# A change to a kernel

A Trainium2 kernel in raw Bass. Each change is traced through the code before it is run; then its result is given, and at the end why.

## The inputs

From the reference program:

~~~python
D_MODEL = 1024
BATCH = 1
SEQ = 512
DEPTH = 2
N_MIXERS = 2
N_A_LAYERS = (DEPTH + 1) // 2
N_B_LAYERS = DEPTH // 2
GDN_HEADS = 8
GDN_DK = 128
GDN_DV = 128
GDN_CONV = 4
GDN_CHUNK = 64
GDN_HK = GDN_HEADS * GDN_DK
GDN_HV = GDN_HEADS * GDN_DV
GDN_IN = 2 * GDN_HK + 2 * GDN_HV + 2 * GDN_HEADS
GDN_CONV_CH = 2 * GDN_HK + GDN_HV
DSW_GROUPS = ((128, 1), (512, 4), (2048, 16))
DSW_N_GROUPS = len(DSW_GROUPS)
DSW_HEADS = 8
DSW_DH = 64
DSW_HG = DSW_HEADS * DSW_DH
DSW_IN = 3 * DSW_N_GROUPS * DSW_HG
REL_BUCKETS = 32
REL_MAX_DIST = 2048
REL_HEADS = DSW_N_GROUPS * DSW_HEADS
FFN_HIDDEN = -(-8 * D_MODEL // (3 * 256)) * 256
RMS_EPS = 1e-6
HEAD_DIM = 64
ROPE_THETA = 10000.0
NORM_EPS = 1e-6
NEG = -1e30
BRANCH_W = D_MODEL // 2
N_BRANCH = 4
NSA_HEADS = BRANCH_W // HEAD_DIM
NSA_KV = 2
NSA_R = NSA_HEADS // NSA_KV
CMP_LEN = 32
CMP_STRIDE = 16
CMP_HIDDEN = 256
SEL_LEN = 64
SEL_TOPK = 16
NSA_WINDOW = 512
SEL_Q_CHUNK = 32
FORCE_BONUS = 1e3
SWA_KV = 2
Q_BLOCK = 128
def setup_inputs(seed=0):
    out = dict(first_inputs(seed))
    for name, value in second_inputs(seed + 1).items():
        if name != "x":
            out[name + "_2"] = value
    return out
def setup_inputs(seed=0):
    import zlib
    import numpy as np
    out = dict(_drawn_inputs(seed))
    spreads = {}
    factors = {'norm_mix': 2.973,
     'gdn_out_norm': 4.472,
     'dsw_q_norm': 27.738,
     'dsw_k_norm': 21.986,
     'swa_sinks_2': 200.0,
     'conv_b_2': 200.0,
     'conv_ln_b_2': 200.0,
     'ffn_conv_b_2': 69.671,
     'norm_ffn': 6.61,
     'rel_bias': 3.225,
     'norm_mix_pre_2': 4.893,
     'norm_mix_post_2': 28.946,
     'norm_ffn_pre_2': 13.969,
     'norm_ffn_post_2': 28.574,
     'nsa_cmp_pos_2': 60.165,
     'conv_ln_g_2': 64.0,
     'pool_scale_2': 11.294,
     'nsa_cmp_w1_2': 2.726}
    for name, (base, spread) in spreads.items():
        noise = np.random.default_rng([zlib.crc32(name.encode()), seed]).standard_normal(out[name].shape)
        drawn = base * np.exp(spread * noise) if base else spread * noise
        out[name] = jnp.asarray(drawn.astype(out[name].dtype))
    for name, factor in factors.items():
        out[name] = (out[name] * factor).astype(out[name].dtype)
    return out
~~~

## The kernel

This version passes the check below. Parts that the changes do not touch are left out, as marked.

~~~python
import math
from contextlib import ExitStack, contextmanager
import numpy as np
import concourse.bass as bass
from concourse import mybir
from concourse.alu_op_type import AluOpType as ALU
F32 = mybir.dt.float32
ACT = mybir.ActivationFunctionType
LOG_AND_EXP, GELU, SILU = 6, 11, 18
NEG_TOP = -3.0e38
AX = mybir.AxisListType
ds = bass.ds
P = 128
S = 512
D = 1024
KT = D // P
TT = S // P
# ... lines 18 to 20 left out
GH, GDK, GCONV, GC = 8, 128, 4, 128
# ... lines 22 to 24 left out
LEVELS = 7
HC = GC // 2
# ... lines 27 to 44 left out
    scaled = np.log(d / np.float32(exact)) / np.float32(math.log(2048 / exact))
    large = exact + (scaled * np.float32(BUCKETS - exact)).astype(np.int32)
    return np.where(dist < exact, dist, np.minimum(large, BUCKETS - 1))
def constant_tables():
    p = np.arange(P)
    row, col = p[:, None], p[None, :]
# ... lines 51 to 54 left out
    levels = []
    near, far = row % HC, col[:, :HC]
# ... lines 57 to 102 left out
    def __init__(self, engine, sem, base=0):
        self.engine, self.sem, self.base, self.n = engine, sem, base, 0
# ... lines 105 to 108 left out
class Core:
    def __init__(self, nc, ctx, ins, out):
# ... lines 111 to 116 left out
        self.kept = nc.dram_tensor("residual", (P, KT, S), F32, kind="Internal").ap()
        self.first_weights = ctx.enter_context(nc.semaphore("first_window_weights"))
        sb = lambda name, shape: ctx.enter_context(nc.sbuf_tensor(name, shape, F32))
# ... lines 120 to 125 left out
        self.cond = sb("cond", [P, KT])
        self.halves_added = sb("halves_added", [P, 16])
        self.gains = sb("modulated_gains", [P, DEPTH * 2 * KT])
        self.ident = sb("ident", [P, P])
# ... lines 130 to 135 left out
        self.ps = ctx.enter_context(nc.psum_tensor("psum", [P, 8, 512], F32))
# ... lines 137 to 147 left out
        bank, used = self.banks[self.turn], self.banks[1 - self.turn]
# ... lines 149 to 158 left out
def stream_weights(sp, c, steps, loads, loaded, done, first=0, ahead=0):
# ... lines 160 to 164 left out
def multiply_steps(pe, c, steps, dmas, loaded, done, freed, tiles, kt, weights, moving, ready=None, ready_from=0,
                   first=0, landed=0):
# ... lines 167 to 184 left out
def set_up(c, ring, w_ab, resets, scalars):
    nc, ins = c.nc, c.ins
    rows = []
    def vectors(name, ap, half=None):
# ... lines 189 to 203 left out
    loads, at = [], 0
# ... lines 205 to 221 left out
    with c.stage(x_rows=[P, TT, D]) as (block, sems, x_rows):
        (cond_loaded, vecs_loaded, cleared, turned, copied, cond_ready, squared, rooted) = sems[:8]
# ... lines 224 to 226 left out
        row, cond_rows = x_rows[:, 0, 0:512], c.slots[0][0:KT, 2 * D:2 * D + P]
# ... lines 228 to 319 left out
ADA_REST = ADA_TILES - ADA_FIRST
ADA_ROWS = 4
ADA_LATE = ADA_REST - ADA_ROWS
class Modulation:
    WIDE, CENTRE = P // 2, P // 2 - 1
    def __init__(self, c, sems, rows=5, columns=7):
        self.c, self.rows, self.columns = c, rows, columns
        self.spaced, self.multiplied, self.kept, self.turned, self.biased = sems
# ... lines 328 to 368 left out
    def __init__(self, c, sems, diagonal, gain, shift=None, bank=0):
        self.c, self.diagonal, self.gain, self.shift, self.bank = c, diagonal, gain, shift, bank
        self.diagonal_ready, self.spread, self.scaled, self.ready = sems
# ... lines 372 to 395 left out
class RowStats:
    LAST = KT - 2
    def __init__(self, c, sems, square, total, bank):
        self.c, self.square, self.total, self.bank = c, square, total, bank
# ... lines 400 to 423 left out
        c, of = self.c, self.c.ps[:, self.bank, :]
        act.wait_ge(self.spread, 1)
        c.nc.scalar.activation(of, of, ACT.Ln, bias=c.eps[:, :], scale=1.0 / D).then_inc(self.rooted, 1)
        act.wait_ge(self.rooted, 1)
        c.nc.scalar.activation(of, of, ACT.Exp, scale=-0.5).then_inc(self.rooted, 1)
# ... lines 429 to 441 left out
        self.loaded, self.done, self.freed, self.before = loaded, done, freed, before
        self.first = before.get("first", 0)
# ... lines 444 to 446 left out
    def sync(self, sp, ahead=0):
# ... lines 448 to 498 left out
class SevenProducts:
    BLOCKS = 4
# ... lines 501 to 503 left out
    HALF = S // 2
    KH = FT // 2
    CHUNKS = ((0, 4), (4, 4), (8, 3))
# ... lines 507 to 512 left out
        self.before = 0
# ... lines 514 to 516 left out
    def operand(self, hidden, name, k):
        at = {"b11": 0, "b21": 0, "b22": 1, "t3": 1}
        if name in at:
            far = name in ("b21", "b22")
# ... lines 521 to 526 left out
    def sync(self, sp, load_in, load_out, ahead=False):
# ... lines 528 to 576 left out
        c, nc, at = self.c, self.c.nc, slice(q * self.HALF, (q + 1) * self.HALF)
# ... lines 578 to 622 left out
        def products(s, bank, hidden, k0, kc, begin, end, folds, first=False):
# ... lines 624 to 696 left out
    def sum_hidden(self, dve, i):
        nc = self.c.nc
        near, far = self.hidden[:, ds(i, 1), :], self.hidden[:, ds(i + self.KH, 1), :]
# ... lines 700 to 709 left out
    def combine(self, dve, n, bank, half, full, c1, c2):
# ... lines 711 to 713 left out
        near, far = slice(0, self.HALF), slice(self.HALF, S)
# ... lines 715 to 744 left out
class LayerAhead:
    HALVES = 2 * ADA_FIRST
    def __init__(self, c, ctx, layer, tile, scratch):
        sb = lambda name, shape: ctx.enter_context(c.nc.sbuf_tensor(name, shape, F32))
        self.c, self.layer, self.scratch = c, layer, scratch
        self.tile = tile.rearrange("p (h k) n -> p h k n", h=2)
        self.scaled = sb("tile_rows", [P, ADA_FIRST, S])
# ... lines 752 to 756 left out
        self.half_loaded = (near_loaded, far_loaded)
# ... lines 758 to 788 left out
    def scale_rows(self, dve, q, u, part):
        c, nc = self.c, self.c.nc
        to = self.scaled[:, ds(q, 1), :]
        if part == 0:
            dve.wait_ge(self.half_loaded[u], q * 16 + 16)
        for at in (2 * part, 2 * part + 1):
            k = 4 * u + at
            row, col = self.tile[:, u, at:at + 1, :], c.cond[:, k:k + 1]
# ... lines 797 to 804 left out
    def sum_tiles(self, pe):
        c, nc = self.c, self.c.nc
        pe.wait_ge(self.link, KT * ADA_FIRST)
        for j in range(ADA_FIRST):
            for t in range(4):
                last = nc.tensor.matmul(c.ps[:, 2, 4 * j + t:4 * j + t + 1], self.scaled[:, j, t * P:(t + 1) * P], c.ones[:, 0:1],
                                        start=True, stop=True)
        last.then_inc(self.summed, 1)
    def add_bias(self, dve):
        c, nc, n = self.c, self.c.nc, 4 * ADA_FIRST
        at, b = 4 * ADA_TILES * self.layer, c.column("b_ada") + 4 * ADA_TILES * self.layer
# ... lines 816 to 819 left out
def swiglu(c, layer, ahead=None):
    nc = c.nc
    w_in, w_out = c.ins["w_ffn_in"][layer, :, :], c.ins["w_ffn_out"][layer, :, :]
    with c.nc.sbuf_tensor(f"ffn_hidden{layer}", [P, FT, S], F32) as hidden:
# ... lines 824 to 911 left out
                def tiles(i, q=None, u=None, first=0):
                    for s in range(first, 2):
                        ffn.combine_in(dve, i, s, gate[:, s, :], up[:, s, :])
                        if q is not None:
                            ahead.scale_rows(dve, q, u, s)
                        dve.wait_ge(ffn.combined, i * 8 + (4 * s + 12))
                        dve.wait_ge(gated, i * 2 + (s + 1))
                        nc.vector.tensor_tensor(hidden[:, ds(i + s * ffn.KH, 1), :], up[:, s, :], gate[:, s, :], ALU.mult
                                                ).then_inc(ffn.multiplied, 1)
                    ffn.sum_hidden(dve, i)
# ... lines 922 to 948 left out
def write_out(c):
    nc = c.nc
    with c.stage(x_rows=[P, TT, D]) as (block, sems, x_rows):
        turned, copied, stored = sems[:3]
# ... lines 953 to 971 left out
def gdn_rows(c, layer, decay_rows, decay_cols, ring, w_ab, resets, scalars):
    nc = c.nc
    G, E, B = range(3)
    with c.stage(stacked=[P, S], work=[GH, 4, S], root=[P, S]) as (block, sems, stacked, work, root):
# ... lines 976 to 980 left out
        row = ring[1][:, 0, :]
# ... lines 982 to 1039 left out
        def _(dve):
# ... lines 1041 to 1058 left out
            dve.wait_ge(turned, 1)
# ... lines 1060 to 1070 left out
class HeadProducts(SevenProducts):
# ... lines 1072 to 1084 left out
        nc, b, at = self.c.nc, lambda j: self.block(self.c.slots[pair], j), n * 8 + 4 * pair
# ... lines 1086 to 1100 left out
    def multiply(self, pe, n, pair, which, first=False):
        c, nc, at = self.c, self.c.nc, n * 8 + 4 * pair
# ... lines 1103 to 1129 left out
    def put(self, to, at, x, y):
        self.c.nc.vector.tensor_tensor(to[..., at], x, y, ALU.add).then_inc(self.combined, 1)
    def combine_early(self, dve, n, pair, c1, c2):
        nc, p, at, step = self.c.nc, self.product, n * 8 + 4 * pair, n * 2 + pair
        u2, u3, u4 = (self.work[:, j, :] for j in range(3))
        near = slice(0, self.HALF)
# ... lines 1136 to 1144 left out
    def combine_late(self, dve, n, pair, c1, c2):
        nc, p, at, step = self.c.nc, self.product, n * 8 + 4 * pair, n * 2 + pair
        u2, u3, u4 = (self.work[:, j, :] for j in range(3))
        far = slice(self.HALF, S)
# ... lines 1149 to 1153 left out
def gdn_heads(c, st, decay_rows, decay_cols):
    nc = c.nc
    G, E, B = range(3)
    with c.stage(two_qkv=[P, 2, 3, S], root=[P, 2, S], picks=[GH, 2, P], hot=[GH, GH], chunkmask=[P, P]) as (
# ... lines 1158 to 1234 left out
        def _(act):
# ... lines 1236 to 1246 left out
            def begin(n, s):
                filter_tile(n, s, 0)
                filter_tile(n, s, 1)
                nc.scalar.activation(picks[:, s, :], c.ones[0:GH, :], ACT.Copy, scale=hot[:, ds(n, 1)]).then_inc(picked, 1)
# ... lines 1251 to 1255 left out
            def head(n, s, follow):
# ... lines 1257 to 1270 left out
                nc.scalar.activation(st["qd"][:, ds(n, 1), :], c.ps[:, 6, :].unsqueeze(1), ACT.Exp).then_inc(grown_ready, 1)
                act.wait_ge(grown_ready, n + 1)
                nc.scalar.activation(st["ends"][:, ds(n, 1), :], st["qd"][:, ds(n, 1), GC - 1:S:GC], ACT.Copy).then_inc(ends_ready, 1)
# ... lines 1274 to 1284 left out
        def _(dve):
            cw = c.column("gdn_conv")
            dve.sem_inc(freed, 2)
# ... lines 1288 to 1303 left out
            def head(n, s, follow):
# ... lines 1305 to 1322 left out
                nc.vector.tensor_tensor(st["qd"][:, ds(n, 1), :], st["qd"][:, ds(n, 1), :], qkv[:, 0:1, :], ALU.mult).then_inc(q_decayed, 1)
# ... lines 1324 to 1326 left out
                link.do(nc.vector.tensor_tensor(decay, decay,
                                                chunkmask[:, :].unsqueeze(1).to_broadcast([P, TT, P]), ALU.mult))
# ... lines 1329 to 1331 left out
                for t in range(TT):
                    at = slice(t * P, (t + 1) * P)
                    nc.vector.tensor_scalar(st["kbg"][:, ds(n, 1), at], c.ps[:, 5, at], decay_cols[:, t, ds(n + 2 * GH, 1)], None, ALU.mult)
                    nc.vector.tensor_scalar(st["kd"][:, ds(n, 1), at], c.ps[:, 5, at], decay_cols[:, t, ds(n + 3 * GH, 1)], None, ALU.mult)
                dve.wait_ge(v_turned, n + 1)
                for t in range(TT):
                    at = slice(t * P, (t + 1) * P)
                    nc.vector.tensor_scalar(st["vb"][:, ds(n, 1), at], c.ps[:, 6, at], decay_cols[:, t, ds(n + 1 * GH, 1)], None, ALU.mult)
                if follow:
                    seven.combine_early(dve, n + 1, 1, raw[2], z(n + 1))
                    seven.combine_late(dve, n + 1, 1, raw[2], z(n + 1))
                dve.wait_ge(products, n + 1)
# ... lines 1344 to 1350 stand in the diff
            seven.sum_inputs(dve, None)
            seven.combine_early(dve, 0, 0, raw[0], raw[1])
            seven.combine_late(dve, 0, 0, raw[0], raw[1])
            convolve(0, 0, (0, 1))
# ... lines 1355 to 1361 left out
def gdn_core(c, layer, st, tu, uu):
    nc = c.nc
    HALF = GH // 2
    nw, og = st["lt"], st["qd"]
    with c.stage(levels=[P, LEVELS, HC], masked=[P, 2, S], pairs=[P, 2, S], inner=[P, 2, S], scaled=[P, ADA_LATE, S],
                 stats=[P, 3, GH]) as (block, sems, levels, masked, pairs, inner, scaled, stats):
# ... lines 1368 to 1376 stand in the diff
        stats_of_x = RowStats(c, sems[30:34], pairs, normed[:, 0, :], FFN_BANK)
        state = masked[:, :, :].rearrange("p a (h d) -> p (a h) d", d=P)
        v_new = inner[:, :, :].rearrange("p a (h d) -> p (a h) d", d=P)
# ... lines 1380 to 1385 stand in the diff
        pair_of = [pairs[:, b // 2, (b % 2) * W:(b % 2 + 1) * W] for b in range(4)]
# ... lines 1387 to 1393 stand in the diff
        def _(sp):
            sp.dma_start(levels[:, :, :], c.const("levels").rearrange("p (l n) -> p l n", l=LEVELS)).then_inc(consts, 16)
            sp.dma_start(c.x[:, :, :], c.kept).then_inc(x_back, 16)
            for j in range(ADA_LATE):
                for half in range(2):
                    if j:
                        sp.wait_ge(taken, 2 * (j - 1) + half + 1)
                    sp.dma_start(tile[:, half, :, :], columns(c.ins["w_ada"][0, :, :], (ADA_FIRST + ADA_ROWS + j) * 512, 512)
                                 [:, half * (KT // 2):(half + 1) * (KT // 2), :]).then_inc(half_loaded[half], 16)
            sp.wait_ge(taken, 2 * ADA_LATE)
            sp.wait_ge(x_done, (LAST + 1) * GH)
            sp.wait_ge(next_cleared, 1)
            first_ffn_weights(c, sp, layer)
            out.sync(sp)
        @block.gpsimd
# ... lines 1409 to 1415 stand in the diff
                j = i * GH + h
                if j >= 4:
                    pool.wait_ge(x_done, j - 3)
                nc.gpsimd.tensor_tensor(tiles(mask_of[h % 4]), lower[:, h, :, 0:HC],
                                        levels[:, i + 1:i + 2, :].to_broadcast([P, TT, HC]), ALU.mult).then_inc(mask_ready, 1)
            pool.sem_inc(next_cleared, 1)
            pool.wait_ge(consts, 16)
            for h in range(PAIRS_AHEAD):
                pair(h)
            for h in range(GH):
                mask(0, h)
                if h + PAIRS_AHEAD < GH:
                    pair(h + PAIRS_AHEAD)
            for i in range(1, LAST):
                for h in range(GH):
# ... lines 1431 to 1436 stand in the diff
            keep_busy(c, pe, 0, CORE_BUSY)
# ... lines 1438 to 1447 stand in the diff
                if i < LAST:
                    pe.wait_ge(mask_ready, j + 1)
                if i == 0:
                    pe.wait_ge(t_begun, h + 1)
                else:
                    pe.wait_ge(tu_ready, j - GH + 1)
                if j >= 2:
# ... lines 1455 to 1484 stand in the diff
                    at = slice(t * P, (t + 1) * P)
# ... lines 1486 to 1492 stand in the diff
                                                start=True, stop=True)
                last.then_inc(ada_summed, 1)
            turn(0)
            turn(1)
            for i in range(LAST):
# ... lines 1498 to 1501 left out
                        outer_products(i, h - 1)
                    if i == 0 and h + 2 < GH:
                        turn(h + 2)
# ... lines 1505 to 1512 stand in the diff
                    keys(h - 2)
            def values(n, f):
                at = slice(n * P, (n + 1) * P)
                if n:
                    pe.wait_ge(s_ready, 2 * n - 1 + f)
                else:
                    pe.wait_ge(tu_ready, (LAST + 1) * GH)
                for j in range(HALF):
                    h = f * HALF + j
                    to = c.ps[:, f, j * P:(j + 1) * P]
                    last = nc.tensor.matmul(to, uu[:, h, at], st["vb"][:, h, at], start=True, stop=(n == 0))
                    if n:
                        last = nc.tensor.matmul(to, nw[:, h, at], state[:, h, :], start=False, stop=True)
                last.then_inc(v_done, 1)
            def outputs(n, f):
                at = slice(n * P, (n + 1) * P)
# ... lines 1529 to 1533 left out
                for j in range(HALF):
                    h = f * HALF + j
                    to = c.ps[:, 2 + f, j * P:(j + 1) * P]
                    if n:
                        nc.tensor.matmul(to, st["qd"][:, h, at], state[:, h, :], start=True, stop=False)
                    last = nc.tensor.matmul(to, st["qk"][:, h, at], v_new[:, h, :], start=(n == 0), stop=True)
                last.then_inc(o_done, 1)
            def updates(n, f):
                at = slice(n * P, (n + 1) * P)
                for j in range(HALF):
                    h = f * HALF + j
                    last = nc.tensor.matmul(c.ps[:, 4 + f, j * P:(j + 1) * P], st["kd"][:, h, at], v_new[:, h, :],
                                            start=True, stop=True)
                last.then_inc(s_done, 1)
            def turn_out(n, f):
# ... lines 1549 to 1553 left out
                for j in range(HALF):
                    last = nc.tensor.transpose(c.ps[:, 6 + f, j * P:(j + 1) * P], normed[:, f, j * P:(j + 1) * P], c.ident[:, :])
                last.then_inc(o_turned, 1)
            pe.wait_ge(w_copied, GH)
            for n in range(NCH + 1):
                if n < NCH:
                    values(n, 0)
                if n:
# ... lines 1562 to 1567 stand in the diff
                if n < NCH - 1:
                    updates(n, 0)
                if n < NCH:
                    outputs(n, 1)
# ... lines 1572 to 1582 left out
                    last.then_inc(out.done, 1)
            stats_of_x.tensor(pe)
            keep_busy(c, pe, 2, 2)
        @block.scalar
# ... lines 1587 to 1593 stand in the diff
                if j >= 2:
                    act.wait_ge(yz_done, j - 1)
                nc.scalar.activation(inner_of[h % 2][at, :], c.ps[at, h % 2, 0:W], ACT.Copy).then_inc(x_copied, 1)
            start(0)
            start(1)
            for i in range(LAST):
                for h in range(GH):
                    copy_inner(i, h)
                    if i == 0 and h + 2 < GH:
                        start(h + 2)
# ... lines 1604 to 1609 stand in the diff
            def copy_values(n, f):
                act.wait_ge(v_done, 2 * n + f + 1)
                if n:
                    act.wait_ge(s_done, 2 * n - 1 + f)
                nc.scalar.activation(v_new[:, f * HALF:(f + 1) * HALF, :],
                                     c.ps[:, f, :].rearrange("p (h d) -> p h d", d=P), ACT.Copy).then_inc(v_copied, 1)
# ... lines 1616 to 1620 left out
            def roots(n, f):
# ... lines 1622 to 1624 left out
                hs = slice(f * HALF, (f + 1) * HALF)
# ... lines 1626 to 1631 left out
                    roots(n, f)
            out.scalar(act, stats_of_x)
        @block.vector
        def _(dve):
# ... lines 1636 to 1656 stand in the diff
                half, at = k // (KT // 2), k % (KT // 2)
                to, row, col = scaled[:, i:i + 1, :], tile[:, half, at:at + 1, :], c.cond[:, k:k + 1]
                if at == 0:
                    dve.wait_ge(half_loaded[half], i * 16 + 16)
                if k == 0:
                    nc.vector.tensor_scalar(to, row, col, None, ALU.mult).then_inc(ada_link, 1)
                else:
                    dve.wait_ge(ada_link, i * KT + k)
                    nc.vector.scalar_tensor_tensor(to, row, col, to, ALU.mult, ALU.add).then_inc(ada_link, 1)
                if at == KT // 2 - 1:
                    dve.wait_ge(ada_link, i * KT + (k + 1))
# ... lines 1668 to 1674 stand in the diff
                    start(h + PAIRS_AHEAD)
                level(i, h)
                j -= ADA_FROM
                if 0 <= j < ADA_SLOTS:
                    for r in range(j * ROWS // ADA_SLOTS, (j + 1) * ROWS // ADA_SLOTS):
# ... lines 1680 to 1682 left out
            nc.vector.tensor_tensor(c.mod[:, at:at + 4 * ADA_LATE], c.ps[:, 3, 0:4 * ADA_LATE], c.vec[:, b + at:b + at + 4 * ADA_LATE], ALU.add
# ... lines 1684 to 1686 left out
            def advance(n, f):
                dve.wait_ge(s_done, 2 * n + f + 1)
                hs = slice(f * HALF, (f + 1) * HALF)
                if n == 0:
                    nc.vector.tensor_copy(state[:, hs, :], c.ps[:, 4 + f, :].rearrange("p (h d) -> p h d", d=P)).then_inc(s_ready, 1)
                    return
                for j in range(HALF):
                    h = f * HALF + j
                    last = nc.vector.scalar_tensor_tensor(state[:, h, :], state[:, h, :], st["ends"][:, h, n:n + 1],
                                                          c.ps[:, 4 + f, j * P:(j + 1) * P], ALU.mult, ALU.add)
                last.then_inc(s_ready, 1)
            def normalise(n, f):
                hs = slice(f * HALF, (f + 1) * HALF)
# ... lines 1700 to 1709 left out
                nc.vector.tensor_tensor(normed[:, f, :].rearrange("p (h d) -> p h d", d=P),
                                        c.ps[:, 2 + f, :].rearrange("p (h d) -> p h d", d=P),
                                        stats[:, 2, hs].unsqueeze(2).to_broadcast([P, HALF, P]), ALU.mult).then_inc(norm_ready, 1)
            def gate(n, f):
                hs, at = slice(f * HALF, (f + 1) * HALF), slice(n * P, (n + 1) * P)
                gain = c.column("gdn_out_norm")
                dve.wait_ge(o_turned, 2 * n + f + 1)
                nc.vector.scalar_tensor_tensor(og[:, hs, at], c.ps[:, 6 + f, :].rearrange("p (h d) -> p h d", d=P),
                                               c.vec[:, gain:gain + 1], st["z"][:, hs, at], ALU.mult, ALU.mult).then_inc(gated, 1)
# ... lines 1719 to 1727 left out
            dve.wait_ge(x_back, 16)
            out.vector(dve, add_gated(c, layer, 2), stats_of_x)
def gated_deltanet(c, layer):
    nc = c.nc
    with ExitStack() as ctx:
        sb = lambda name, shape: ctx.enter_context(nc.sbuf_tensor(name, shape, F32))
        st = {"z": sb("silu_z", [P, GH, S]), "qd": sb("q_decayed", [P, GH, S]), "qk": sb("qk_decayed", [P, GH, S]),
              "lt": sb("l_transposed", [P, GH, S]), "kbg": sb("keys_beta_decay", [P, GH, S]),
# ... lines 1736 to 1755 left out
class WindowProducts(SevenProducts):
# ... lines 1757 to 1768 left out
        at = 4 * max(g - 1, 0)
# ... lines 1770 to 1776 left out
        nc, b, at = self.c.nc, lambda j: self.block(self.c.slots[m % 2], j), 4 * (m - 1)
# ... lines 1778 to 1782 left out
        nc, b, at = self.c.nc, lambda j: self.block(self.c.slots[m % 2], j), 4 * (m - 1)
# ... lines 1784 to 1787 left out
        bank, half = self.PLACE[r]
        return self.c.ps[:, bank, half * self.HALF:(half + 1) * self.HALF]
    def moving(self, m, name, k):
        if name[0] == "t":
            return self.sums_in[:, int(name[1]) - 1, k, :]
        far, half = name in ("b21", "b22"), name == "b22"
        return self.h_of[m // (WH // 2)][:, k + far * (KT // 2), half * self.HALF:(half + 1) * self.HALF]
    def multiply(self, pe, m, which):
        c, nc, at, g = self.c, self.c.nc, 4 * (m - 1), m // (WH // 2)
# ... lines 1797 to 1818 left out
        nc, p, at = self.c.nc, self.product, 4 * (m - 1)
# ... lines 1820 to 1829 left out
        nc, p, at = self.c.nc, self.product, 4 * (m - 1)
# ... lines 1831 to 1845 left out
def window_attention(c, layer, scratch, biases, o_groups, neg_max, sums, tile):
    nc = c.nc
    NP = WH // 2
    NM, NR = WG * NP, WG * NP * TT
    with c.stage(square=[P, 2, S], root=[P, 2, 8], key_root=[P, S], q_two=[P, 2, S], k_two=[P, 2, S], v_rows=[P, 2, TT, P],
# ... lines 1851 to 1861 left out
        half_loaded = (near_loaded, far_loaded)
# ... lines 1863 to 1865 left out
        LAST = NM - 1
# ... lines 1867 to 1893 left out
        def _(sp):
            def load_half(j, half):
                if j:
                    sp.wait_ge(taken, 2 * (j - 1) + half + 1)
                w = columns(c.ins["w_ada"][1, :, :], (ADA_FIRST + j) * 512, 512)
                sp.dma_start(tile[:, half, :, :], w[:, half * (KT // 2):(half + 1) * (KT // 2), :]).then_inc(half_loaded[half], 16)
# ... lines 1900 to 1925 left out
        def _(pe):
# ... lines 1927 to 1984 left out
            def scores(r):
                m = r // TT
                b, first, nk = keys(r)
# ... lines 1988 to 1998 left out
            def attend(r):
                m = r // TT
                b, first, nk = keys(r)
# ... lines 2002 to 2012 left out
            def turn(r):
                b, first, nk = keys(r)
# ... lines 2015 to 2138 left out
        def _(dve):
# ... lines 2140 to 2165 left out
            def scale_part(r):
                j, b = r // TT, r % TT
                half = b // 2
                to = scaled[:, j % 2, :]
# ... lines 2170 to 2173 left out
                for k in range(2 * b, 2 * b + 2):
                    col, row = c.cond[:, k:k + 1], tile[:, half, k % (KT // 2), :]
# ... lines 2176 to 2218 left out
def window_combine(c, o_groups, neg_max, sums, o):
    nc = c.nc
    WO = 8 * P
    with c.stage(order=[P, WO + 8], mine=[P, 2, TT, 2, WH, TT], weights=[P, WG, TT, WH], top=[P, TT, WH], total=[P, TT, WH],
                 wide=[P, 2, WG, TT, 2, 64], part=[P, 3, S]) as (block, sems, order, mine, weights, top, total, wide, part):
        (consts, masked, ordered, dve_link, differed, exped, weighed, widened, spread, scaled, added, pool_added, next_cleared, x_back) = sems[:14]
# ... lines 2225 to 2274 left out
        def _(dve):
# ... lines 2276 to 2303 left out
            for pair in range(4):
                for g in range(WG):
# ... lines 2306 to 2309 left out
                    to = (o[:, pair, :], part[:, 0, :], part[:, 1 + pair % 2, :])[g]
# ... lines 2311 to 2319 left out
def dilated_attention(c, layer, ahead, scratch):
    nc = c.nc
    with ExitStack() as ctx:
        sb = lambda name, shape: ctx.enter_context(nc.sbuf_tensor(name, shape, F32))
# ... lines 2324 to 2332 left out
    at = c.column(name)
# ... lines 2334 to 2359 left out
    sems = c.next_sems()
    for s, tile in enumerate(compressed_weights(c)):
        sp.wait_ge(done, FT + 3 * SevenProducts.PAIRS + 1 + s)
        for half in range(2):
# ... lines 2364 to 2366 left out
class AttendProducts(SevenProducts):
# ... lines 2368 to 2384 left out
        nc, b, at = self.c.nc, lambda j: self.block(self.c.slots[slot], j), 4 * q
# ... lines 2386 to 2390 left out
        nc, b, at = self.c.nc, lambda j: self.block(self.c.slots[slot], j), 4 * q
# ... lines 2392 to 2396 left out
    def moving(self, name, k):
        if name[0] == "t":
            return self.sums_in[:, int(name[1]) - 1, k, :]
        far, half = name in ("b21", "b22"), name == "b22"
        return self.c.h[:, k + far * (KT // 2), half * self.HALF:(half + 1) * self.HALF]
    def multiply(self, pe, q, slot, far_free):
        c, nc, at = self.c, self.c.nc, 4 * q
# ... lines 2404 to 2422 left out
    def combine_pair(self, dve, q, done, count, t):
        nc, p, at = self.c.nc, self.product, 4 * q
        u2, u3, u4 = (self.work[:, j, :] for j in range(3))
        c1, c2, near, far = self.raw[:, t, :], self.raw[:, t + 1, :], slice(0, self.HALF), slice(self.HALF, S)
# ... lines 2427 to 2440 left out
def attend(c, layer, gates, w1, o_nsa, o_swa, sums_in):
# ... lines 2442 to 2452 left out
    RING = 3
# ... lines 2454 to 2464 left out
        at = br * 8 + g * 4
# ... lines 2466 to 2471 left out
    with c.stage(w2=[P, 2, 2, 64], rope=[P, 2, S], band=[P, 2 * P], causal=[P, S],
# ... lines 2473 to 2491 left out
        after = c.next_sems()
# ... lines 2493 to 2499 left out
        def _(sp):
# ... lines 2501 to 2503 left out
            def swap_halves(g, j):
                for i, t in enumerate(ROPED):
# ... lines 2506 to 2515 left out
                    for block_of in range(4):
                        to, at = 32 * block_of, 32 * (block_of ^ 1)
# ... lines 2518 to 2736 left out
        def _(act):
# ... lines 2738 to 2779 left out
            for g in range(GROUPS):
# ... lines 2781 to 2785 left out
                for t in range(NR + 2):
# ... lines 2787 to 2798 left out
                    if t < NR:
# ... lines 2800 to 2802 left out
                        for a in range(2):
                            for i in range(len(tiles)):
                                st = stats[:, :, t % RING, a, i:i + 1]
# ... lines 2806 to 2822 left out
        def _(dve):
# ... lines 2824 to 2844 left out
            for g in range(GROUPS):
# ... lines 2846 to 2866 left out
                for t in range(NR + 1):
# ... lines 2868 to 2871 left out
                    if t < NR:
                        w, tiles = rounds[t]
                        n, br = len(tiles), tiles[0][0]
                        st = stats[:, :, t % RING, :, 0:n]
# ... lines 2876 to 2901 left out
                    if t >= 1:
# ... lines 2903 to 2905 left out
                        st = stats[:, :, u % RING, :, 0:n]
# ... lines 2907 to 2934 left out
class SevenSteps(SevenProducts):
# ... lines 2936 to 2945 left out
    def operand(self, name, k):
        N = KT // 2
        if name in ("b11", "b21", "b22"):
            far = name in ("b21", "b22")
# ... lines 2950 to 2952 left out
    def sum_inputs(self, dve, n):
# ... lines 2954 to 2957 left out
        of = ((t1, b12, b11), (t2, b22, t1), (t3, b22, b12), (t4, b21, t2))
        if n in (1, 3):
            dve.wait_ge(self.t_in, (n + 1) // 2)
        to, a, b = of[n]
# ... lines 2962 to 3006 left out
def conv_pool_gates(c, layer, o_conv, o_pool, gates, sums_in):
    nc, w_in, w_gate = c.nc, c.ins["w_in_2"], c.ins["w_gate_2"]
    CT = BW // P
    PAD, PPAD = CONVW - 1, POOLW[-1] - 1
    GLU, POOL, SEVEN, STEPS = CT, CT // 2, 20, 22
    FIRST_GATE = GLU + POOL
# ... lines 3013 to 3202 left out
    def __init__(self, c, sems, out, gain, square, total, diagonal, next_norm=True):
# ... lines 3204 to 3441 left out
        nc.scalar.activation(self.z(n), y, ACT.Copy, scale=self.post(n)).then_inc(self.late_kept, 1)
# ... lines 3443 to 3469 left out
    at = (2 * D if n < KT // 2 else 0) + n % 2 * D
# ... lines 3471 to 3478 left out
        kept, taken, squared, crossed, summed, out_near, out_far, next_cleared = sems[6:14]
# ... lines 3480 to 3667 left out
def conv_ffn(c, layer, late_room, sums_in):
    nc = c.nc
    w_up, w_down = c.ins["ffn_w_up_2"], c.ins["ffn_w_down_2"]
    with c.nc.sbuf_tensor(f"conv_ffn_hidden{layer}", [P, FT, S], F32) as hidden:
# ... lines 3672 to 3757 left out
def second_block(c):
    nc = c.nc
    for layer in range(DEPTH):
        with ExitStack() as ctx:
            sb = lambda name, shape: ctx.enter_context(nc.sbuf_tensor(f"{name}{layer}", shape, F32))
# ... lines 3763 to 3766 left out
            sb = lambda name, shape: branches.enter_context(nc.sbuf_tensor(f"{name}{layer}", shape, F32))
# ... lines 3768 to 3799 left out
~~~

## The check

Each version is built for the chip and then run in the instruction-level simulator with its race detector on. The run must end, and the outputs must be finite and agree with the reference within bounds. A version can fail by a data race, a semaphore race, a deadlock, NaN or inf, wrong values, a read of memory that it has not written, or a refusal by the build. The simulator fills memory that was never written with NaN and refuses most reads of bytes that still belong to an earlier tile.

## Change 1, to the kernel above

~~~diff
--- before.py
+++ after.py
@@ -1344,7 +1344,7 @@
                 flat = decay.rearrange("p t n -> p (t n)")
                 nc.vector.tensor_tensor(st["qk"][:, ds(n, 1), :], c.ps[:, 7, :], flat, ALU.mult)
                 made = c.ps[:, 4, :].rearrange("p (t n) -> p t n", t=TT)
-                near, far = (st["lt"][half, ds(n, 1), :].rearrange("p a (t n) -> p (a t) n", t=TT) for half in (slice(0, HC), slice(HC, P)))
+                near, far = (st["lt"][half, ds(n, 1), :].rearrange("p a (t n) -> p (a t) n", t=TT) for half in (slice(HC, P), slice(0, HC)))
                 nc.vector.tensor_tensor(near, made[0:HC, :, :], decay[0:HC, :, :], ALU.mult)
                 nc.vector.tensor_tensor(far[:, :, 0:HC], made[HC:P, :, HC:P], decay[HC:P, :, HC:P], ALU.mult).then_inc(freed, 1)
             dve.wait_ge(c.x_kept, 16)
@@ -1368,9 +1368,9 @@
         normed, tile = scaled[:, 0:2, :], c.slots[1][:, :].rearrange("p (a k n) -> p a k n", a=2, k=KT // 2)
         (mask_ready, pair_ready, started, turned, x_done, x_copied, yz_done, cleared, tu_ready,
          w_done, w_copied, v_done, v_copied, o_done, squared, summed, rooted, inverted, norm_ready, o_turned, gated,
-         s_done, s_ready) = sems[:23]
+         s_done, s_ready, widened) = sems[:24]
         consts, t_begun = sems[28:30]
-        x_back = sems[41]
+        x_back, pool_link = sems[41:43]
         half_loaded, (taken, ada_link, ada_summed, ada_biased, next_cleared) = sems[34:36], sems[36:41]
         out = ProjectOut(c, lambda n: columns(c.ins["gdn_w_out"][0, :, :], n * P, P), GH, lambda k: og[:, k, :],
                          sems[24:26], sems[26], sems[27])
@@ -1380,6 +1380,7 @@
         square = pairs
         LAST = LEVELS - 2
         BLOCKS = (slice(0, HC), slice(HC, P))
+        CROSSED = ((BLOCKS[0], BLOCKS[1]), (BLOCKS[1], BLOCKS[0]))
         W = TT * HC
         CHUNKS = [slice(t * HC, (t + 1) * HC) for t in range(TT)]
         mask_of = [masked[:, b // 2, (b % 2) * W:(b % 2 + 1) * W] for b in range(4)]
@@ -1387,7 +1388,8 @@
         inner_of = [inner[:, b, 0:W] for b in range(2)]
         lower = st["lt"][:, :, :].rearrange("p h (t n) -> p h t n", t=TT)
         full = uu.rearrange("p h (t n) -> p h t n", t=TT)
-        PAIRS_AHEAD, ADA_FROM, ADA_SLOTS = 3, 4, 40
+        PAIRS_AHEAD, ADA_FROM, ADA_SLOTS = 3, 1, 36
+        POOL_ROW = ADA_LATE - 1
         def tiles(ap):
             return ap.rearrange("p (t n) -> p t n", t=TT)
         @block.sync
@@ -1409,7 +1411,7 @@
         def _(pool):
             def pair(h):
                 if h >= 4:
-                    pool.wait_ge(started, h - 3)
+                    pool.wait_ge(turned, h - 3)
                 nc.gpsimd.tensor_tensor(tiles(pair_of[h % 4]), lower[:, h, :, 0:HC],
                                         levels[:, 0:1, :].to_broadcast([P, TT, HC]), ALU.mult).then_inc(pair_ready, 1)
             def mask(i, h):
@@ -1431,6 +1433,20 @@
                     mask(i, h)
                 if i == 1:
                     nc.gpsimd.memset(full[:, :, :, 0:HC], 0.0).then_inc(cleared, 1)
+            to = scaled[:, POOL_ROW, :]
+            for k in range(KT):
+                half, at = k // (KT // 2), k % (KT // 2)
+                row, col = tile[:, half, at, :], c.cond[:, k:k + 1]
+                if at == 0:
+                    pool.wait_ge(half_loaded[half], ADA_LATE * 16)
+                nc.gpsimd.tensor_scalar(row if k else to, row, col, None, ALU.mult).then_inc(pool_link, 1)
+                if k:
+                    pool.wait_ge(pool_link, 2 * k)
+                    nc.gpsimd.tensor_tensor(to, to, row, ALU.add).then_inc(pool_link, 1)
+                if at == KT // 2 - 1:
+                    pool.wait_ge(pool_link, 2 * k + 1)
+                    pool.wait_ge(taken, 2 * POOL_ROW + half)
+                    pool.sem_inc(taken, 1)
         @block.tensor
         def _(pe):
             pe.sem_inc(out.done, 2)
@@ -1438,10 +1454,14 @@
             def turn(h):
                 pe.wait_ge(started, h + 1)
                 if h >= 2:
-                    pe.wait_ge(t_begun, h - 1)
+                    pe.wait_ge(t_begun, h)
+                first, bank = pair_of[h % 4], 4 if h == 1 else 6
                 for at in CHUNKS:
                     for b in BLOCKS:
-                        last = nc.tensor.matmul(c.ps[b, 6 + h % 2, at], tu[b, h, 1, at], c.ident[b, b], start=True, stop=True)
+                        nc.tensor.matmul(c.ps[b, bank, at], first[b, at], c.ident[b, b], start=True, stop=True)
+                    for b, other in CROSSED:
+                        last = nc.tensor.matmul(c.ps[other, bank + 1, at], c.ident[b, b], first[b, at],
+                                                start=True, stop=True)
                 last.then_inc(turned, 1)
             def inner_product(i, h):
                 j = i * GH + h
@@ -1455,30 +1475,30 @@
                     pe.wait_ge(x_copied, j - 1)
                 for t, at in enumerate(CHUNKS):
                     if i < LAST:
-                        for b in BLOCKS:
-                            last = nc.tensor.matmul(c.ps[b, h % 2, at], mask_of[h % 4][b, at], tu[b, h, 0, at], start=True, stop=True)
+                        for b, other in CROSSED:
+                            last = nc.tensor.matmul(c.ps[b, h % 2, at], mask_of[h % 4][other, at], tu[other, h, 0, at], start=True, stop=True)
                     else:
-                        last = nc.tensor.matmul(c.ps[HC:P, h % 2, at], lower[0:HC, h, t, HC:P], tu[0:HC, h, 0, at], start=True, stop=True)
+                        last = nc.tensor.matmul(c.ps[HC:P, h % 2, at], lower[HC:P, h, t, HC:P], tu[HC:P, h, 0, at], start=True, stop=True)
                 last.then_inc(x_done, 1)
             def outer_products(i, h):
-                j, bank = i * GH + h, 2 + h % 4
+                j, bank = i * GH + h, 2 + h % 2 * 2
                 pe.wait_ge(x_copied, j + 1)
-                if j >= 4:
-                    pe.wait_ge(tu_ready, j - 3)
+                if j >= 2:
+                    pe.wait_ge(tu_ready, j - 1)
                 x = inner_of[h % 2]
                 if i < LAST:
                     for at in CHUNKS:
-                        for b in BLOCKS[0:1] if i == LAST - 1 else BLOCKS:
-                            nc.tensor.matmul(c.ps[b, bank, at], tu[b, h, 1, at], x[b, at], start=True, stop=True)
-                    for t, at in enumerate(CHUNKS):
+                        for b, other in CROSSED:
+                            nc.tensor.matmul(c.ps[other, bank, at], tu[b, h, 1, at], x[b, at], start=True, stop=True)
                         for b in BLOCKS:
-                            last = nc.tensor.matmul(c.ps[b, bank, W + t * HC:W + (t + 1) * HC], x[b, at], tu[b, h, 1, at], start=True, stop=True)
+                            last = nc.tensor.matmul(c.ps[b, bank + 1, at], x[b, at], tu[b, h, 1, at], start=True, stop=True)
                 else:
-                    for t, at in enumerate(CHUNKS):
-                        last = nc.tensor.matmul(c.ps[0:HC, bank, at], x[HC:P, at], full[HC:P, h, t, HC:P], start=True, stop=True)
+                    for at in CHUNKS:
+                        last = nc.tensor.matmul(c.ps[0:HC, bank, at], x[HC:P, at], tu[HC:P, h, 1, at], start=True, stop=True)
                 last.then_inc(yz_done, 1)
             def keys(h):
                 pe.wait_ge(tu_ready, LAST * GH + (h + 1))
+                pe.wait_ge(widened, h + 1)
                 if h >= 2:
                     pe.wait_ge(w_copied, h - 1)
                 for t in range(1, TT):
@@ -1486,7 +1506,8 @@
                     last = nc.tensor.matmul(c.ps[:, 6 + h % 2, at], st["kbg"][:, h, at], uu[:, h, at], start=True, stop=True)
                 last.then_inc(w_done, 1)
             def sum_tiles():
-                pe.wait_ge(ada_link, KT * ADA_LATE)
+                pe.wait_ge(ada_link, KT * POOL_ROW)
+                pe.wait_ge(pool_link, 2 * KT - 1)
                 for j in range(ADA_LATE):
                     for t in range(4):
                         last = nc.tensor.matmul(c.ps[:, 3, 4 * j + t:4 * j + t + 1], scaled[:, j, t * P:(t + 1) * P], c.ones[:, 0:1],
@@ -1505,8 +1526,6 @@
             for h in range(GH + 2):
                 if h < GH:
                     inner_product(LAST, h)
-                if h == GH:
-                    sum_tiles()
                 if 1 <= h <= GH:
                     outer_products(LAST, h - 1)
                 if h >= 2:
@@ -1562,6 +1581,8 @@
                     turn_out(n - 1, 0)
                 if n < NCH:
                     values(n, 1)
+                    if n == 0:
+                        sum_tiles()
                     outputs(n, 0)
                 if n:
                     turn_out(n - 1, 1)
@@ -1587,7 +1608,7 @@
         def _(act):
             def start(h):
                 act.wait_ge(turned, h + 1)
-                nc.scalar.activation(tu[:, h, 0, :], c.ps[:, 6 + h % 2, 0:W], ACT.Copy).then_inc(t_begun, 1)
+                nc.scalar.activation(tu[:, h, :, :], c.ps[:, 4:6, 0:W] if h == 1 else c.ps[:, 6:8, 0:W], ACT.Copy).then_inc(t_begun, 1)
             def copy_inner(i, h):
                 j, at = i * GH + h, slice(0, P) if i < LAST else BLOCKS[1]
                 act.wait_ge(x_done, j + 1)
@@ -1604,6 +1625,12 @@
             for h in range(GH + 2):
                 if h < GH:
                     copy_inner(LAST, h)
+                    if h == 0:
+                        act.wait_ge(cleared, 1)
+                    act.wait_ge(tu_ready, (LAST - 1) * GH + (h + 1))
+                    for b in BLOCKS:
+                        last = nc.scalar.activation(full[b, h, :, b], tiles(tu[b, h, 1, :]), ACT.Copy)
+                    last.then_inc(widened, 1)
                 if h >= 2:
                     act.wait_ge(w_done, h - 1)
                     nc.scalar.activation(nw[:, h - 2, P:S], c.ps[:, 6 + h % 2, P:S], ACT.Copy, scale=-1.0).then_inc(w_copied, 1)
@@ -1636,21 +1663,15 @@
             dve.sem_inc(out.freed, 2)
             def start(h):
                 dve.wait_ge(pair_ready, h + 1)
-                nc.vector.tensor_tensor(tiles(tu[:, h, 1, :]), levels[:, LEVELS - 1:LEVELS, :].to_broadcast([P, TT, HC]),
-                                        tiles(pair_of[h % 4]), ALU.subtract).then_inc(started, 1)
+                first = tiles(pair_of[h % 4])
+                nc.vector.tensor_tensor(first, levels[:, LEVELS - 1:LEVELS, :].to_broadcast([P, TT, HC]),
+                                        first, ALU.subtract).then_inc(started, 1)
             def level(i, h):
-                j, bank = i * GH + h, 2 + h % 4
+                j, bank = i * GH + h, 2 + h % 2 * 2
                 dve.wait_ge(yz_done, j + 1)
-                if i < LAST - 1:
-                    both = tu[:, h, :, :].rearrange("p a n -> p (a n)")
-                    nc.vector.tensor_tensor(both, both, c.ps[:, bank, :], ALU.subtract).then_inc(tu_ready, 1)
-                elif i == LAST - 1:
-                    nc.vector.tensor_tensor(tu[0:HC, h, 0, :], tu[0:HC, h, 0, :], c.ps[0:HC, bank, 0:W], ALU.subtract)
-                    if h == 0:
-                        dve.wait_ge(cleared, 1)
-                    for b in BLOCKS:
-                        last = nc.vector.tensor_tensor(full[b, h, :, b], tiles(tu[b, h, 1, :]), tiles(c.ps[b, bank, W:S]), ALU.subtract)
-                    last.then_inc(tu_ready, 1)
+                if i < LAST:
+                    both = tu[:, h, :, :]
+                    nc.vector.tensor_tensor(both, both, c.ps[:, bank:bank + 2, 0:W], ALU.subtract).then_inc(tu_ready, 1)
                 else:
                     nc.vector.tensor_scalar(full[0:HC, h, :, HC:P], tiles(c.ps[0:HC, bank, 0:W]), -1.0, None, ALU.mult).then_inc(tu_ready, 1)
             def scale_row(i, k):
@@ -1668,7 +1689,7 @@
                     dve.sem_inc(taken, 1)
             for h in range(PAIRS_AHEAD):
                 start(h)
-            ROWS = KT * ADA_LATE
+            ROWS = KT * POOL_ROW
             for j in range((LAST + 1) * GH):
                 i, h = j // GH, j % GH
                 if i == 0 and h + PAIRS_AHEAD < GH:
~~~

### Trace

1. Hunks in order.
   - gdn_heads: `near`/`far` swap the partition halves of `st["lt"]`.
   - gdn_core: semaphores `widened` (sems[23]) and `pool_link` (sems[42]); `CROSSED`; `ADA_FROM, ADA_SLOTS = 1, 36`; `POOL_ROW`.
   - Pool: `pair` waits on `turned`; a new loop scales row POOL_ROW of `scaled`, using `tile`, `taken`, `pool_link`.
   - PE: `turn` makes both tu planes in banks 4/5 or 6/7; inner and outer products are crossed over the halves; outer banks become 2/3 and 4/5; `keys` also waits on `widened`; `sum_tiles` has new waits and moves after `values(0, 1)`.
   - ACT: `start` copies two banks; the widening of tu into `full` moves here from DVE.
   - DVE: `start` works in place in `pair_of`; `level` becomes one two-bank subtract; ROWS shrinks.

2. The lt layout. `near` is now lt[64:128], all 128 columns, from made[0:64]; `far[:, :, 0:HC]` is lt[0:64], columns 0:64, from made[64:128]. Both inputs of each instruction start on the same partition, so only the output moves by a half; dim 0 still steps one row. Pool reads `lower[:, h, :, 0:HC]`: both halves are written. The last level reads `lower[HC:P, h, t, HC:P]`, written by `near`. No unwritten byte is read. The mask tables use `row % HC`, the same for either half.

3. The algebra. Partition half b of the pair holds block `other`. `turn`: ps[b, bank] = first[b].T, so tu[b,0] is T of block other; ps[other, bank+1] = first[b], so tu[other,1] is U of block other, at its own half.
   Inner: mask[other] (block b) and tu[other,0] (T of b) give X_b at half b. Outer: U_b.T X_b goes to ps[other, bank], subtracted from tu[other,0] = T_b; X_b.T U_b goes to ps[b, bank+1], subtracted from tu[b,1] = U_b.
   Last: lower[64:128, 64:128 columns] is the off-diagonal of L transposed, tu[64:128,0] is T of block 0; X.T times tu[64:128,1] = U of block 1 lands in ps[0:64] and is negated into full[0:64, HC:P]. Values agree with the old formula.

4. Do two row tiles write one bank and quadrant at once? The Trainium skill's PSUM page gives that as a collision. In `turn`, `bank` takes row b to columns b, and `bank+1` row b to columns other: each quadrant has one row tile per bank. Outer: in `bank`, the lower half comes only from row 64 and the upper only from row 0; `bank+1` is uncrossed. Inner: one source per half within a product, and the last level's change of source in the upper half waits on `x_copied` j-1. Between unlike uses waits stand: turn(1) in banks 4/5, then outer(0,1), has `t_begun` 2 waited for by inner(0,1). Closed.

5. Bank reuse. Turn(2) reuses 6/7 after `t_begun >= 2`, both starts done; turn(7) waits 7, so start(6) is done. Outer at j uses 2/3 (even h) or 4/5 (odd), waits `tu_ready >= j-1`, which is level j-2, the previous reader of that pair. At j=2 that is 1, level 0; at j=47, 46, level 45. The count is exact.

6. Pair buffers. DVE start(h) subtracts in place after `pair_ready`; PE reads after `started`; Pool's pair(4) overwrites slot 0 after `turned >= 1`, completion of turn(0). pair(7) waits 4, turn(3), which reads slot 3. Ordered.
   Could this cycle? Pool reaches pair(7) after mask(0,4), needing x_done 1 and turn(3); turn(3) needs started 4 (DVE at j=0) and t_begun 3 (ACT after copy_inner(0,0)). None needs pair(7). start(7) at j=4 precedes level(0,4), also harmless. No cycle.

7. Level in place: tu[:, h, :, :] is [P,2,256], ps[:, bank:bank+2, 0:W] the same. It waits yz_done j+1, after both products read tu. First tu values come from ACT, reached through `t_begun` and PE. One PSUM input only.

8. Widening. ACT waits `cleared`, then `tu_ready` (LAST-1)*GH+h+1 = 32+h+1, which is level 4 of head h, the last write of tu. It writes full[b,h,:,b]; the memset covers columns 0:HC and is finished; DVE's last write is the disjoint [0:64, HC:P]. [64:128, 0:HC] stays zero. `keys` waits widened h+1 and tu_ready 40+h+1; `values` follows keys(7), so it has widened 8. The ACT wait on w_done h-1 needs keys(h-2), whose widened h-1 was raised two iterations earlier. No deadlock.

9. Pool's row. pool_link: k=0 gives 1; after the product of k it is 2k, the wait; after the sum 2k+1. At k=7 the total is 15 = 2*KT-1, which PE awaits. Every wait needs all earlier increments, so Q7 cores cannot run ahead harmfully. All operands are SBUF, as the engine requires.
   `half_loaded >= ADA_LATE*16` is the last DMA of that half. DVE's rows stop at POOL_ROW-1, leaving taken 2*POOL_ROW; SP's last wait before a load is 2*ADA_LATE-2, the same value. Pool waits 2*POOL_ROW, raises to +1, waits +1, raises to 2*ADA_LATE. Do two engines' increments race? Pool's come only after DVE's full count. Rows of each half are released after pool_link 7 or 15, so the next slot loads are ordered.

10. `sum_tiles` now writes bank 3 after `values(0)` waited tu_ready 48, so level reads of bank 3 are over. scaled rows 0 and 1 become `normed` only after DVE's bias add in its program. outputs(0,1) writes bank 3 also: what orders it behind the DVE bias add? The waits of `outputs` are left out; the hazard has the same two accesses and the same DVE place as in the earlier order, where nothing shown other than those waits could order it, and moving the sum earlier or later among PE work before outputs does not remove them. DVE's add needs only ada_summed, raised before that output, so it cannot cycle.

11. Slots: j from 1 to 36 inside 48 iterations covers r 0 to ROWS-1, all DVE rows. sems[42] needs a list of at least 43; its length is left out, and no printed line reuses 23 or 42.

12. The riskiest new access is ACT's widened write and its read by `keys`, closed by `pe.wait_ge(widened, h + 1)`. Remaining doubt lies only in unseen lines (waits in `outputs`, the semaphore count). The forecast is a pass.

Verdict before the run: it passes the check (chance of passing: 84 in 100).

### Result

The version failed with a data race.

~~~text
RaceCondition: Single-core race (core 0)
WRITE(weight_slot0) without proper synchronization with prior op READ(weight_slot0) which is PE instruction #1914, but this WRITE is only synchronized with PE instructions through #1913. The current op is SDMA packets on HWDGE queue of SP (qSPDynamicHW) engines 0,1,2,3,4,5,6,7,8,9,10,11,12,13,14,15 (#79 on engine 0).
Prior Instruction I-3847 :  PE Matmult wait:S[bank0_8]>=45 out=[dt.float32@psum_set+1024:[[4096, 64], [1, 64]]] in=[dt.float32@weight_slot0_set+265472:[[4096, 64], [1, 64]], dt.float32@inner_2246_set+65536:[[1024, 64], [1, 64]]] start_tensor_calc=True stop_tensor_calc=True tile_size=(64, 64) tile_position=(64, 0) 
Current Instruction I-2292 :  SP DMACopy out=[dt.float32@weight_slot0_set+3072:[[4096, 128], [128, 8], [1, 128]], R64[SP_bcreg0_lo:SP_bcreg0_hi]] in=[dt.float32@in_gdn_w_out_set:R[SP_tmp_2290][[1024, 128], [131072, 8], [1, 128]], R64[SP_bcreg0_lo:SP_bcreg0_hi]] queue=qSPDynamicHW mode=Copy oob_is_err=True cce_op=AluOpType.bypass single_packet=False ant_dge_precooked=True  update:S[bank0_24]+=16
~~~

## Trying a fix

The SP load of `gdn_w_out` is the current write, into `weight_slot0` at element 3072 of each row. The unsynchronised read is PE #1914; SP is ordered only through #1913. Its 265472 is 64*4096 + 3328, and 3328 = 6*512 + 256: `tu[HC:P, 6, 1, 0:64]`. Output 1024 is bank 2, and wait 45 is j-1 for j=46, so it is `outer_products(LAST, 6)`. The change made that product read `tu` instead of `full`, yet SP still waits `x_done` 48, raised by `inner_product(LAST, 7)`, one product earlier. A repair must cover both last-level outer products issued after `inner_product(LAST, 7)`: `yz_done` 48. ACT's widening now reads `tu` too, and its head 7 follows `x_copied` 48, so `yz_done` cannot cover it; `widened` 8 must be awaited as well. SP's gate before the loads serves both.

~~~diff
--- before.py
+++ after.py
@@ -1404,5 +1404,6 @@
                                  [:, half * (KT // 2):(half + 1) * (KT // 2), :]).then_inc(half_loaded[half], 16)
             sp.wait_ge(taken, 2 * ADA_LATE)
-            sp.wait_ge(x_done, (LAST + 1) * GH)
+            sp.wait_ge(yz_done, (LAST + 1) * GH)
+            sp.wait_ge(widened, GH)
             sp.wait_ge(next_cleared, 1)
             first_ffn_weights(c, sp, layer)
~~~

`yz_done` reaches exactly 48 after the last PE read of `tu`, and it follows every inner product, so dropping `x_done` there loses nothing. `widened` reaches exactly 8 after ACT's last read. Neither count depends on the loads behind this gate, so no cycle is visible. The remaining risk is a second fault behind the first, most likely bank 3 between the DVE bias add and `outputs(0, 1)`, whose waits are left out. Chance of passing: 85 in 100.

The patched version passed the check.

The run confirms that the release waits close the reported race and that no bank 3 fault appears in the check; the patched version was not run on a chip. The patch cures the fault and keeps the whole change. The loads of `first_ffn_weights` and `out.sync` now also wait for the last outer product and widening. The `widened` wait rests on the code; no run tested it alone.

## Why change 1 failed

The deciding rule is that SP may issue the load only after a wait that is ordered behind every read of the bytes that the load overwrites. The Trainium skill's DMA page says that DMA engines wait on no semaphore and that any wait happens on the issuing sequencer before dispatch, so a chip is exposed too; whether its timing would lose there has not been run. Before the change, the last product read `full` and DVE's widening was behind `tu_ready` 40, which `inner_product(LAST, 7)` awaits, so `x_done` 48 sufficed.

The trace in hindsight. No step visited SP's `sp.wait_ge(x_done, (LAST + 1) * GH)`. Step 3 recorded that the last product uses "tu[64:128,1] = U of block 1", and step 8 that ACT widens `tu` into `full`, but neither asked who overwrites `tu` next. Step 9 checked SP only for `taken`.

The print was enough to raise the question, although the line that places `tu` in a slot is left out. SP waits for `x_done` before `first_ffn_weights` and `out.sync`. The last inner product reads `lower` and `tu`; `lower` is `st["lt"]`, with a buffer of its own, so the wait points to `tu`.

Step 12 named the widened write as the riskiest access and closed it with the wait in `keys`. That wait protects `full`; the source `tu` stayed open. Its claim that "Remaining doubt lies only in unseen lines" was false as well, since the wait of SP that no longer suffices is printed.

Step 10 leaned on the earlier order of the bias add for bank 3 instead of a quoted line. The patched version leaves those lines as the change made them and passed the check, so no fault is shown there.

To carry over. When a change makes a later instruction, or another engine, read a buffer that a DMA afterwards reuses, find the wait that releases the buffer to the DMA and check that its count can be reached only after the new last readers have finished, whether it counts them itself or counts something ordered after them.
